# A change to a kernel

A Trainium2 kernel in raw Bass. Each change is traced through the code before it is run; then its result is given, and at the end why.

## The inputs

From the reference program:

~~~python
D_MODEL = 1024
BATCH = 1
SEQ = 512
DEPTH = 2
EPS = 1e-6
MLSTM_HEADS = 4
MLSTM_HEAD_DIM = 128
MLSTM_WIDTH = MLSTM_HEADS * MLSTM_HEAD_DIM
MLSTM_CHUNK = 128
CONV_GROUPS = 4
CONV_CH = D_MODEL // 2
CONV_K = 3
IN0_WIDTH = 4 * MLSTM_WIDTH + 2 * MLSTM_HEADS + 3 * CONV_CH
MIX0_WIDTH = MLSTM_WIDTH + CONV_CH
SB_HEADS = 16
SB_HEAD_DIM = D_MODEL // SB_HEADS
SB_BLOCK = 128
PEER_HEADS = 8
PEER_NKEYS = 128
PEER_EXPERTS = PEER_NKEYS * PEER_NKEYS
PEER_QDIM = 256
PEER_HALF = PEER_QDIM // 2
PEER_TOPK = 16
PEER_TOKEN_BLOCK = 128
kernel_name = "hybrid_mlstm_conv_stickbreak_peer"
_drawn_inputs = setup_inputs
def setup_inputs(seed: int = 0) -> dict:
    key = jax.random.key(seed)
    ks = iter(jax.random.split(key, 40))
    nrm = lambda shape, s: jax.random.normal(next(ks), shape, jnp.float32) * s
    gain = lambda n: 1.0 + 0.02 * jax.random.normal(next(ks), (n,), jnp.float32)
    D = D_MODEL
    inp = {}
    inp["x"] = nrm((BATCH, SEQ, D), 1.0)
    inp["c"] = nrm((BATCH, D), 1.0)
    inp["l0_ada_w"] = nrm((D, 6 * D), 0.2 * D ** -0.5)
    inp["l0_ada_b"] = nrm((6 * D,), 0.01)
    inp["l0_norm_mix"] = gain(D)
    inp["l0_w_in"] = nrm((D, IN0_WIDTH), D ** -0.5)
    inp["l0_b_igate"] = nrm((MLSTM_HEADS,), 0.5)
    inp["l0_b_fgate"] = jnp.linspace(3.0, 6.0, MLSTM_HEADS, dtype=jnp.float32) + nrm((MLSTM_HEADS,), 0.1)
    inp["l0_conv_w"] = nrm((CONV_K, CONV_CH), CONV_K ** -0.5)
    inp["l0_mlstm_norm"] = gain(MLSTM_WIDTH)
    inp["l0_w_out"] = nrm((MIX0_WIDTH, D), MIX0_WIDTH ** -0.5)
    inp["l0_norm_ffn"] = gain(D)
    inp["l0_peer_wq"] = nrm((D, PEER_HEADS * PEER_QDIM), D ** -0.5)
    inp["l0_peer_k1"] = nrm((PEER_NKEYS, PEER_HALF), PEER_HALF ** -0.5)
    inp["l0_peer_k2"] = nrm((PEER_NKEYS, PEER_HALF), PEER_HALF ** -0.5)
    inp["l0_peer_u"] = nrm((PEER_EXPERTS, D), D ** -0.5)
    inp["l0_peer_v"] = nrm((PEER_EXPERTS, D), PEER_HEADS ** -0.5)
    inp["l1_ada_w"] = nrm((D, 6 * D), 0.2 * D ** -0.5)
    inp["l1_ada_b"] = nrm((6 * D,), 0.01)
    inp["l1_norm_mix"] = gain(D)
    inp["l1_w_qkv"] = nrm((D, 3 * D), D ** -0.5)
    inp["l1_q_norm"] = gain(SB_HEAD_DIM)
    inp["l1_k_norm"] = gain(SB_HEAD_DIM)
    inp["l1_w_out"] = nrm((D, D), D ** -0.5)
    inp["l1_norm_ffn"] = gain(D)
    inp["l1_peer_wq"] = nrm((D, PEER_HEADS * PEER_QDIM), D ** -0.5)
    inp["l1_peer_k1"] = nrm((PEER_NKEYS, PEER_HALF), PEER_HALF ** -0.5)
    inp["l1_peer_k2"] = nrm((PEER_NKEYS, PEER_HALF), PEER_HALF ** -0.5)
    inp["l1_peer_u"] = nrm((PEER_EXPERTS, D), D ** -0.5)
    inp["l1_peer_v"] = nrm((PEER_EXPERTS, D), PEER_HEADS ** -0.5)
    return inp
def setup_inputs(seed=0):
    import zlib
    import numpy as np
    out = dict(_drawn_inputs(seed))
    spreads = {}
    factors = {'l0_b_igate': 43.312,
     'l0_mlstm_norm': 2.868,
     'l1_ada_b': 2.75,
     'l1_norm_mix': 3.281,
     'l1_q_norm': 6.577,
     'l1_k_norm': 6.454,
     'l1_norm_ffn': 10.156}
    for name, (base, spread) in spreads.items():
        noise = np.random.default_rng([zlib.crc32(name.encode()), seed]).standard_normal(out[name].shape)
        drawn = base * np.exp(spread * noise) if base else spread * noise
        out[name] = __import__('jax').numpy.asarray(drawn.astype(out[name].dtype))
    for name, factor in factors.items():
        out[name] = (out[name] * factor).astype(out[name].dtype)
    return out
~~~

## The kernel

This version passes the check below. Parts that the changes do not touch are left out, as marked.

~~~python
from contextlib import ExitStack
import concourse.bass as bass
from concourse import mybir
F32 = mybir.dt.float32
F32R = mybir.dt.float32r
BF16 = mybir.dt.bfloat16
U32 = mybir.dt.uint32
ALU = mybir.AluOpType
ACT = mybir.ActivationFunctionType
AX_X = mybir.AxisListType.X
ds = bass.ds
P = 128
SEQ = 512
D = 1024
DC = D // P
EPS = 1e-6
CH = SEQ // P
# ... lines 18 to 24 left out
KEPT = 4
A_RING = 4
UNIT = 4
# ... lines 28 to 32 left out
PICKS = PH * TOPK
# ... lines 34 to 38 left out
PIECES = 4
# ... lines 40 to 49 left out
Z_HALF = 96
# ... lines 51 to 70 left out
N_OUT = DC
# ... lines 72 to 83 left out
WQ = (WQ0, WQ1)
DENSE = (DENSE0, DENSE1)
OUTP = (OUT0, OUT1)
RING = 4
LEAD = 3
ADA = 6 * DC
def evacuators():
    dense = "a" * NKEYS + "n" * (NKEYS - DC) + "d" * DC
    layer = "d" * N_OUT + "a" * N_WQ + dense
    return "a" * N_IN + layer + "a" * N_QKV + layer
COUNTS = {"scores": N_WQ, "sc": N_WQ, "ranked": N_WQ, "gate_arg": 1, "gate_exp": 1, "ex": 3, "ex_tp": 3,
          "exT": 5, "hot": QUADS, "one": QUADS, "one_lo": QUADS, "gate_lo": 1, "g_mm": QUADS, "g_hi": QUADS, "g_out": QUADS, "stored0": 16 * PIECES * ((STORED + 1) // 2), "stored1": 16 * PIECES * (STORED // 2), "picked": 2,
          "h_rows": 1, "h_copied": 1, "v_row": 16 * PICKS // V_ROWS, "dotted": PICKS, "z_gel": 2,
          "added": PICKS, "acc": DENSE_C - 1, "y_rows": 2 * DENSE_C, "turned": DC,
# ... lines 98 to 110 stand in the diff
QKV_COL = V_COL + V_DOTS
OUT1_COL = QKV_COL + QKV_DOTS
N_ADA = 10 * DC
ADA_SPARE = 4
OUT_FIRST = 3
# ... lines 116 to 119 left out
def emptied(kind, t):
    return EVAC[:t + 1].count(kind)
def build(nc, stream, x_t, c, ada, ada_b, gains, gate_b, conv_w, mnorm, keys, qk_norm, u0, v0, u1, v1, out_t):
# ... lines 123 to 134 left out
    ident = sb("ident", [P, P])
    identb = sb("identb", [P, P], BF16)
    ones = sb("ones", [P, P])
    mean = sb("mean", [P, 1])
    root_mean = sb("root_mean", [P, CH])
# ... lines 140 to 145 left out
    mod = sb("mod", [P, 2, ADA])
    adab = sb("adab", [P, 2, ADA])
    gain = sb("gain", [P, 4, DC])
    scol = sb("scol", [P, 4, DC])
    g1p = sb("g1p", [P, 4, DC])
# ... lines 151 to 162 left out
    w_hi = sb("w_hi", [P, RING, D], F32R)
    w_lo = sb("w_lo", [P, RING, D], F32R)
    xT = sb("xT", [P, DC, SEQ])
    h_hi_at = place[0]
    h_hi = sb("h_hi", [P, DC, SEQ], F32R)
    h_lo_at = place[0]
    h_lo = sb("h_lo", [P, DC, SEQ], F32R)
# ... lines 170 to 174 left out
    ada_first = sb("ada_first", [P, DC, 2, D])
    place[0] = arena + 64 * KB
    sq = sb("sq", [P, 2, SEQ])
    acc = sb("acc", [P, SEQ])
    hw = sb("hw", [P, DC, SEQ])
# ... lines 180 to 294 left out
    banks = ctx.enter_context(nc.psum_tensor("banks", [P, RING, SEQ], F32))
    bank = [banks[:, i, :] for i in range(RING)]
    gbank = [ctx.enter_context(nc.psum_tensor(f"gbank{i}", [P, QUAD, 2, NKEYS], F32)) for i in range(2)]
    misc = [gbank[i // 2][:, 2 * (i % 2):2 * (i % 2) + 2].rearrange("p t n e -> p (t n e)") for i in range(4)]
# ... lines 299 to 305 left out
    def S(name):
        if name not in sems:
            sems[name] = ctx.enter_context(nc.semaphore(name))
        return sems[name]
    landed = [S(f"landed{i}") for i in range(RING)]
    split_hi, split_lo, tile_done = S("split_hi"), S("split_lo"), S("tile_done")
    emptied_sem = {"a": S("emptied_a"), "d": S("emptied_d")}
# ... lines 313 to 316 left out
    def zq(h, j, n):
        b = (bank, misc)[h % 2][min(j, 2)]
        return b[:, 0:P] if j == 3 else b[:, n * P:]
    def obank(h):
        return (bank, misc)[h % 2][3]
# ... lines 322 to 324 left out
    def _(sp_):
        def load(i, s):
            sp_.dma_start(raw[:, s, :], stream[ds(i * RING + s, 1), :, :].rearrange("a p n -> p (a n)")
                          ).then_inc(landed[s], 16)
        def load_x(q):
            rows = slice(2 * q, 2 * q + 2)
# ... lines 331 to 337 stand in the diff
        load_x(1)
        load_first_ada(1)
        load_x(2)
        load_x(3)
        load(0, 0)
# ... lines 343 to 359 left out
        def load_unit(layer, u):
# ... lines 361 to 363 left out
            own = ds((u * UNIT - KEPT) % NKEYS, UNIT)
            sp_.dma_start(gates[:, u % 2, :, :, :], g_dram[layer].rearrange("b p e t -> p b e t")[
                :, :, own, :]).then_inc(S(f"unit{u % 2}"), 16)
            if u * UNIT >= KEPT:
# ... lines 368 to 370 left out
                sp_.dma_start(gin[:, u % 2, :, :], gel_dram[layer].rearrange("e p t -> p e t")[
                    :, own, :]).then_inc(S(f"unit{u % 2}"), 16)
        done = RING
        for layer in range(2):
# ... lines 375 to 390 left out
    def _(pool):
# ... lines 392 to 398 left out
        pool.memset(mean[:], 1.0 / D).then_inc(S("mean_ready"), 1)
# ... lines 400 to 422 left out
        def low(t, off=0):
            s = t % RING
            pool.wait_ge(split_hi, t + 1 + off)
            pool.tensor_tensor(w_lo[:, s, :], raw[:, s, :], w_hi[:, s, :].bitcast(F32),
                               ALU.subtract).then_inc(split_lo, 1)
# ... lines 428 to 447 left out
        def peer(layer):
# ... lines 449 to 459 left out
            pool.wait_ge(tile_done, DENSE[layer] + NKEYS)
# ... lines 461 to 470 left out
    def _(act):
        def high(t, off=0):
            if t >= N_TILES:
                return
            s = t % RING
            act.wait_ge(landed[s], 16 * (t // RING + 1) + off * (16 // RING))
            wait(act, tile_done, t - RING + 1 + off)
            act.activation(w_hi[:, s, :], raw[:, s, :], ACT.Copy).then_inc(split_hi, 1)
# ... lines 479 to 482 left out
        def square(tag, k, x_ready):
            act.wait_ge(*x_ready)
            wait(act, S("norm_acc"), normed(tag, "acc") + k - 1)
            act.activation(sq[:, k % 2, :], xT[:, k, :], ACT.Square).then_inc(S("norm_sq"), 1)
        def ada_load(n):
            b = n % 4
            wait(act, S("ada_used"), n - 3)
            act.dma_start((ada_w, ada_more)[b // 2][:, b % 2, :], ada[2 * DC + n]).then_inc(S(f"ada{b}"), 16)
        def v_ada_load(i):
            act.wait_ge(S("ada_used"), 4 * DC + V_COL + max(i - 1, 0))
            act.dma_start(ada_w[:, i % 2, :], ada[6 * DC + V_COL + i]).then_inc(S(f"ada{i % 2}"), 16)
        def spare_load(tile, col, first, i):
# ... lines 495 to 501 stand in the diff
        for k in range(DC):
            square("n0", k, (S(f"x_landed{k // 2}"), 16))
            if k == 2:
                act.wait_ge(S("const_ready"), 1)
                act.activation(rowsel[:], rowsel_f[:], ACT.Copy)
            if k in (5, 6):
                high(k - 5)
        for t in range(2, RING):
            high(t)
        def norm(tag):
            l, part = SHIFT[tag]
            act.wait_ge(S("norm_var"), normed(tag, "var") + 1)
            act.activation(root_mean[:], root_mean[:], ACT.Sqrt).then_inc(S("norm_std"), 1)
            for k in range(DC):
                act.wait_ge(S("norm_y"), normed(tag, "y") + k + 1)
                act.activation(h_hi[:, k, :], hw[:, k, :], ACT.Identity, bias=mod[:, l, part + k:part + k + 1]
                               ).then_inc(S("norm_hi"), 1)
# ... lines 519 to 521 left out
        def row_log():
# ... lines 523 to 525 left out
            act.activation(t1[:], t1[:], ACT.Ln, bias=1.0).then_inc(S("row_ln"), 1)
# ... lines 527 to 540 left out
        def head_work(h, step, beside=None):
# ... lines 542 to 547 left out
            elif step == 2:
# ... lines 549 to 553 left out
                act.activation(qw[:, h, :], qT[:, h, :], ACT.Square).then_inc(S("hm_sq"), 1)
            elif step == 3:
                act.wait_ge(S("hm_var"), h + 1)
                act.activation(den_w[:, h, :], den_w[:, h, :], ACT.Sqrt).then_inc(S("hm_std"), 1)
        def conv_high(k):
            act.wait_ge(S("conv"), k + 1)
            act.activation(h_hi[:, HEADS + k, :], chT[:, k, :], ACT.Copy).then_inc(S("conv_hi"), 1)
        for m in range(N_IN):
# ... lines 562 to 564 left out
            act.wait_ge(tile_done, t + 1)
# ... lines 566 to 568 left out
            e = emptied_sem["a"]
# ... lines 570 to 587 left out
            if m == ADA_FROM - 1:
                act.wait_ge(S("norm_lo"), normed("n0", "lo") + DC)
# ... lines 590 to 592 left out
            if HEADS_FROM <= m < N_IN - 1:
                head_work(*divmod(m - HEADS_FROM, 4), beside=t + 1 + LEAD if m == N_IN - 2 else None)
        def mixed(h):
            act.wait_ge(S("mix"), h + 1)
            act.activation(h_hi[:, h, :], qT[:, h, :], ACT.Copy).then_inc(S("mix_hi"), 1)
        for k in range(1, HEADS):
            conv_high(k)
        high(OUT0 + LEAD)
        for h in range(HEADS - 1):
# ... lines 602 to 610 stand in the diff
                if m == 0:
                    for i in range(ADA_SPARE):
                        spare_load(ada_out, (0, OUT1_COL)[layer], (0, OUT_DOTS + QKV_DOTS)[layer], i)
                elif layer == 0 and m == 3 or layer and m < 5:
                    for i in range(2):
                        spare_load(ada_out, (0, OUT1_COL)[layer], (0, OUT_DOTS + QKV_DOTS)[layer],
# ... lines 617 to 623 stand in the diff
                               ACT.Copy).then_inc(S("sc"), 1)
            for m in range(N_WQ):
                t = WQ[layer] + m
                high(t + LEAD)
                act.wait_ge(tile_done, t + 1)
                wait(act, S("scores"), past["scores"] + m - 1)
                act.activation(qs[:, m % 2, :], bank[t % RING][:], ACT.Copy
                               ).then_inc(emptied_sem["a"], 1)
# ... lines 632 to 634 left out
            t0 = DENSE[layer]
            stored = [S(f"gel_stored{s}") for s in range(4)]
            def u_tile(n, off=0, quads=()):
                t, s = t0 + n, n % 4
                high(t + LEAD, off)
                for q in quads:
                    gates_high(q)
                act.wait_ge(tile_done, t + 1 + off)
                wait(act, stored[s], past["gel_stored"] + 16 * (n // 4) + off * 4)
                act.activation(gel[:, s, :], bank[t % 2][:, 0:DENSE_T], ACT.Gelu).then_inc(emptied_sem["a"], 1)
                if n < NKEYS - KEPT:
                    act.wait_ge(emptied_sem["a"], emptied("a", t) + off)
# ... lines 647 to 689 left out
            def store_piece(b, i):
                own = slice(i * NKEYS // PIECES, (i + 1) * NKEYS // PIECES)
                act.wait_ge(S("g_out"), past["g_out"] + BATCH_QUADS * (b + 1))
                act.dma_start(g_dram[layer][b][:, own].rearrange("p e t -> p (e t)"),
                              stage[:, b % 2, own, :].rearrange("p e t -> p (e t)")).then_inc(S(f"stored{b % 2}"), 16)
            def a_high(n, off=0):
                x = gel[:, n % 4, :] if n < KEPT else gin[:, n // UNIT % 2, n % UNIT, :]
                act.wait_ge(S("product"), past["product"] + n + 1 + off)
# ... lines 698 to 711 left out
            def gelu_rows(n):
                own = slice(n * Z_HALF, Z_HALF if n == 0 else PICKS)
                act.wait_ge(S("dotted"), past["dotted"] + own.stop)
                act.activation(z[:, own], z[:, own], ACT.Gelu).then_inc(S("z_gel"), 1)
# ... lines 716 to 726 left out
            def summed(c):
                if c < DENSE_C - 1:
                    act.wait_ge(S("acc"), past["acc"] + c + 1)
                else:
                    act.wait_ge(tile_done, t0 + 2 * NKEYS)
# ... lines 732 to 734 left out
            if layer == 0:
                for k in range(DC):
                    square("n1", k, (emptied_sem["d"], emptied("d", t0 + 2 * NKEYS - DC + k)))
# ... lines 738 to 743 left out
        def root(m):
            act.wait_ge(S("qk_var"), m + 1)
            act.activation(qrs[:], qrs[:], ACT.Sqrt).then_inc(S("qk_std"), 1)
# ... lines 747 to 813 left out
        for m in range(DC):
            act.wait_ge(emptied_sem["d"], emptied("d", N_TILES - 1) - DC + m + 1)
            act.dma_start(out_t[:, m, :], xT[:, m, :]).then_inc(S("out_stored"), 16)
    @block.tensor
    def _(pe):
        def tile(t, hi, lo, off=0, ready=None, width=SEQ, more=None):
            b = bank[t % RING]
            pe.wait_ge(split_lo, t + 1 + off)
            if t >= RING:
                k = EVAC[t - RING]
                pe.wait_ge(emptied_sem[k], emptied(k, t - RING) + off)
# ... lines 825 to 835 left out
            mm.then_inc(tile_done, 1)
        def h_tile(t, **kw):
            tile(t, lambda k: h_hi[:, k, :], lambda k: h_lo[:, k, :], **kw)
        def u_tile(t, off=0, ready=None):
            pe.wait_ge(split_lo, t + 1 + off)
            pe.wait_ge(emptied_sem["a"], emptied("a", t - 2) + off)
# ... lines 842 to 850 left out
            mm.then_inc(tile_done, 1)
        def v_tile(layer, v):
# ... lines 853 to 856 left out
            if v == 0:
                pe.wait_ge(emptied_sem["a"], emptied("a", t - 1))
                pe.wait_ge(S("g_out"), past["g_out"] + QUADS)
            hi, lo = w_hi[:, t % RING, :], w_lo[:, t % RING, :]
            for c in range(DENSE_C):
                own = slice(c * P, (c + 1) * P)
# ... lines 863 to 867 left out
                if v == NKEYS - 1 and c < DENSE_C - 1:
                    mm.then_inc(S("acc"), 1)
            mm.then_inc(tile_done, 1)
        def turn_sums(layer):
# ... lines 872 to 874 left out
            for k in range(DC):
                if k >= 4:
                    pe.wait_ge(emptied_sem["d"], emptied("d", DENSE[layer] + 2 * NKEYS - DC + k - 4))
                own = slice(k * P, (k + 1) * P)
# ... lines 879 to 882 left out
        def norm(tag):
            first, out = BY_VECTOR[tag], square_sums_of(tag)
            if first:
                pe.wait_ge(S("norm_acc"), normed(tag, "acc") + first)
                for c in range(CH):
                    pe.matmul(out[:, c:c + 1], acc[:, c * P:(c + 1) * P], mean[:], start=(c == 0), stop=False,
                              skip_group_check=True)
            for k in range(first, DC):
                pe.wait_ge(S("norm_sq"), normed(tag, "sq") + k + 1)
                for c in range(CH):
                    last = pe.matmul(out[:, c:c + 1], sq[:, k % 2, c * P:(c + 1) * P], mean[:],
                                     start=(k == 0 and c == 0), stop=(k == DC - 1), skip_group_check=True)
                last.then_inc(S("norm_acc"), 1)
            if tag == "n0":
                pe.wait_ge(S("const_ready"), 1)
            pe.wait_ge(S("norm_root"), normed(tag, "root") + 1)
            for c in range(CH):
                last = pe.matmul(misc[1][:, c * P:(c + 1) * P], root_mean[:, c:c + 1].to_broadcast([P, P]), ident[:],
                                 start=True, stop=True)
            last.then_inc(S("norm_rstd"), 1)
        def begin(t):
            pe.wait_ge(split_lo, t + 1)
            if t >= RING:
                pe.wait_ge(emptied_sem[EVAC[t - RING]], emptied(EVAC[t - RING], t - RING))
        def highs(t, k, first):
            w = slice(k * P, (k + 1) * P)
            pe.matmul(bank[t % RING][:], w_hi[:, t % RING, w], h_hi[:, k, :], start=first, stop=False)
            pe.matmul(bank[t % RING][:], w_lo[:, t % RING, w], h_hi[:, k, :], start=False, stop=False)
        def lows(t, k, last):
            mm = pe.matmul(bank[t % RING][:], w_hi[:, t % RING, k * P:(k + 1) * P], h_lo[:, k, :], start=False,
# ... lines 913 to 918 stand in the diff
                for k in range(DC):
                    if t == t0:
                        pe.wait_ge(S("norm_hi"), normed(tag, "hi") + k + 1)
                    highs(t, k, k == 0)
            for t in (t0, t0 + 1):
                for k in range(DC):
                    if t == t0:
                        pe.wait_ge(S("norm_lo"), normed(tag, "lo") + k + 1)
                    lows(t, k, k == DC - 1)
        def ring_by_rows(t0, ks, by_rows, hi_ready, lo_ready):
            for n, k in enumerate(ks[:by_rows]):
                hi_ready(k)
                for t in range(t0, t0 + RING):
                    if n == 0:
                        begin(t)
# ... lines 934 to 990 left out
        def in_tiles():
            late = IN0 + RING - 1
            for k in range(DC):
                pe.wait_ge(S("norm_hi"), normed("n0", "hi") + k + 1)
# ... lines 995 to 999 left out
                pe.wait_ge(S("norm_lo"), normed("n0", "lo") + k + 1)
# ... lines 1001 to 1005 left out
        for m in range(N_IN):
# ... lines 1007 to 1028 left out
            if m == HEADS_FROM:
                pe.wait_ge(S("cols"), 3)
                pe.wait_ge(S("row_low"), 1)
                pe.wait_ge(emptied_sem["a"], emptied("a", IN0 + 12))
# ... lines 1033 to 1044 left out
        def out_tiles():
            for k in [*range(HEADS, DC), *range(HEADS)]:
                mixed_high(k)
                for t in range(OUT0, OUT0 + OUT_FIRST):
                    if k == HEADS:
                        begin(t)
                    highs(t, k, k == HEADS)
                mixed_low(k)
# ... lines 1053 to 1063 stand in the diff
                for k in range(CH):
                    last = pe.matmul(misc[m % 2][:, k * P:(k + 1) * P], qs[:, m % 2, k * P:(k + 1) * P],
                                     keysT[:, layer, m % 2, :], start=True, stop=True)
# ... lines 1067 to 1073 stand in the diff
                    scores(m - 1)
            scores(N_WQ - 1)
            t0 = DENSE[layer]
            def turn_h():
                for k in range(DC):
                    out = gbank[1][:].rearrange("p t n e -> p (t n) e")[:, k, :]
                    for n, h in enumerate((h_hi, h_lo)):
                        last = pe.matmul(out, h[:, k, DENSE_T:].bitcast(F32), ident[:], start=(n == 0),
                                         stop=(n == 1))
                last.then_inc(S("h_rows"), 1)
            for n in range(4):
                u_tile(t0 + n)
            turn_h()
            with pe.Fori(0, (U_EARLY - 4) // 4) as i:
                for n in range(4, 8):
                    u_tile(t0 + n, off=i * 4)
# ... lines 1090 to 1126 left out
        def turn_v(k):
            pe.wait_ge(emptied_sem["a"], emptied("a", QKV1 + 2 * DC + k))
# ... lines 1129 to 1135 left out
                first_tiles("n1", QKV1)
# ... lines 1137 to 1146 left out
        def logits(h):
            o, m = HD * (h % 2), h // 2
            for j in range(CH):
# ... lines 1150 to 1153 left out
                last = pe.matmul(zq(h, j, j)[:, 0:P], identb[:], masked[:], start=False, stop=True,
                                 skip_group_check=True)
                if j != 2:
                    last.then_inc(S("z"), 2 if j == 3 else 1)
        def log_weights(h):
            pe.wait_ge(S("sp_hi"), CH * (h + 1))
            pe.wait_ge(S("sp_lo"), CH * (h + 1))
            for j in range(CH):
                for part_ in (sp_hi, sp_lo):
                    last = pe.matmul(zq(h, j, j), negtri_r[:], part_[:, j, j * P:], start=False, stop=True,
                                     skip_group_check=True)
# ... lines 1165 to 1169 left out
        def weighted(h):
# ... lines 1171 to 1174 left out
            for j in range(CH):
                pe.wait_ge(S("att"), CH * h + j + 1)
                last = pe.matmul(obank(h)[o:o + HD, j * P:], av[:, j, h * HD:(h + 1) * HD],
                                 att[:, j, j * P:], start=(j == 0), stop=(j == CH - 1), skip_group_check=True)
            last.then_inc(S("att_out"), 1)
        logits(0)
        for h in range(SB_HEADS):
            if h + 1 < SB_HEADS:
                logits(h + 1)
            if h:
                weighted(h - 1)
# ... lines 1186 to 1192 stand in the diff
    def _(dve):
        links = [0]
        def link(ins):
            links[0] += 1
            ins.then_inc(S("dve_link"), 1)
            dve.wait_ge(S("dve_link"), links[0])
        def ada_dot(row, dst):
            dve.tensor_tensor_reduce(row, row, cvec[:], 1.0, 0.0, ALU.mult, ALU.add, dst).then_inc(S("ada_used"), 1)
        def v_mod_dot(i):
            dve.wait_ge(S(f"ada{i % 2}"), 16 * (DC + i // 2 + 1))
# ... lines 1203 to 1209 stand in the diff
            return dve.tensor_tensor(mod[:, 1, first:end], mod[:, 1, first:end], adab[:, 1, first:end], ALU.add)
        def columns(n, l, part):
            return dve.scalar_tensor_tensor(out=scol[:, n, :], in0=mod[:, l, part + DC:part + 2 * DC], scalar=1.0,
                                     in1=gain[:, n, :], op0=ALU.add, op1=ALU.mult)
        def add_square(tag, k):
            dve.wait_ge(S("norm_sq"), normed(tag, "sq") + k + 1)
            if k == 0:
                dve.tensor_copy(acc[:], sq[:, 0, :]).then_inc(S("norm_acc"), 1)
            else:
                dve.wait_ge(S("norm_acc"), normed(tag, "acc") + k)
                dve.tensor_tensor(acc[:], acc[:], sq[:, k % 2, :], ALU.add).then_inc(S("norm_acc"), 1)
        def first_lows(t):
            dve.wait_ge(split_hi, t + 1)
            dve.tensor_tensor(w_lo[:, t, :], raw[:, t, :], w_hi[:, t, :].bitcast(F32), ALU.subtract
                              ).then_inc(split_lo, 1)
        def root(tag):
            dve.wait_ge(S("norm_acc"), normed(tag, "acc") + DC)
            dve.tensor_scalar(root_mean[:], square_sums_of(tag)[:, 0:CH], EPS, None, ALU.add).then_inc(S("norm_var"), 1)
            if tag == "n0":
                first_lows(2)
            dve.wait_ge(S("norm_std"), normed(tag, "std") + 1)
            dve.reciprocal(root_mean[:], root_mean[:]).then_inc(S("norm_root"), 1)
            if tag == "n0":
                first_lows(3)
            dve.wait_ge(S("norm_rstd"), normed(tag, "rstd") + 1)
        def norm(tag, n):
            l, part = SHIFT[tag]
            for k in range(DC):
                dve.scalar_tensor_tensor(out=hw[:, k, :], in0=xT[:, k, :], scalar=scol[:, n, k:k + 1], in1=misc[1][:],
                                         op0=ALU.mult, op1=ALU.mult).then_inc(S("norm_y"), 1)
            for k in range(DC):
                dve.wait_ge(S("norm_y"), normed(tag, "y") + k + 1)
                dve.wait_ge(S("norm_hi"), normed(tag, "hi") + k + 1)
                dve.scalar_tensor_tensor(out=h_lo[:, k, :], in0=hw[:, k, :], scalar=mod[:, l, part + k:part + k + 1],
                                         in1=h_hi[:, k, :].bitcast(F32), op0=ALU.add, op1=ALU.subtract
                                         ).then_inc(S("norm_lo"), 1)
        def x_update(t, m, n, off=0, width=SEQ):
            dve.wait_ge(tile_done, t + 1 + off)
            if emptied("d", t) > DC:
                dve.wait_ge(emptied_sem["d"], emptied("d", t) - DC + off)
            x = xT[:, m, 0:width]
            dve.scalar_tensor_tensor(out=x, in0=bank[t % RING][:, 0:width], scalar=g1p[:, n, m:m + 1],
# ... lines 1252 to 1258 stand in the diff
            link(last)
        def first_columns(k):
            dve.scalar_tensor_tensor(out=scol[:, 0, k:k + 1], in0=mod[:, 0, DC + k:DC + k + 1],
                                     scalar=gain[:, 0, k:k + 1], in1=gain_b[:, k:k + 1], op0=ALU.mult, op1=ALU.add)
            link(dve.tensor_tensor(mod[:, 0, k:k + 1], mod[:, 0, k:k + 1], adab[:, 0, k:k + 1], ALU.add))
# ... lines 1264 to 1266 left out
        dve.tensor_scalar(qkn[:, 0:1], qkn[:, 0:1], float(HD) ** -0.5, None, ALU.mult)
        link(dve.scalar_tensor_tensor(out=gain_b[:], in0=adab[:, 0, DC:2 * DC], scalar=1.0, in1=gain[:, 0, :],
                                      op0=ALU.add, op1=ALU.mult))
# ... lines 1270 to 1277 left out
        def first_low(k):
            dve.wait_ge(S("norm_hi"), normed("n0", "hi") + k + 1)
            dve.scalar_tensor_tensor(out=h_lo[:, k, :], in0=hw[:, k, :], scalar=mod[:, 0, k:k + 1],
                                     in1=h_hi[:, k, :].bitcast(F32), op0=ALU.add, op1=ALU.subtract
                                     ).then_inc(S("norm_lo"), 1)
        for k in range(DC):
# ... lines 1284 to 1286 left out
            dve.scalar_tensor_tensor(out=hw[:, k, :], in0=xT[:, k, :], scalar=scol[:, 0, k:k + 1], in1=misc[1][:],
                                     op0=ALU.mult, op1=ALU.mult).then_inc(S("norm_y"), 1)
# ... lines 1289 to 1291 left out
        dve.wait_ge(emptied_sem["a"], 1)
# ... lines 1293 to 1322 left out
        dve.tensor_tensor(emrow[:], mrow[:], bsum, ALU.add).then_inc(S("row_m"), 1)
        def first_ada(n):
            b = n % 4
            dve.wait_ge(S(f"ada{b}"), 16 * (n // 4 + 1))
# ... lines 1327 to 1347 left out
        def head_work(h, step):
            w0, w1, w2, hm = pt[:], qw[:, h, :], den_w[:, h, :], qT[:, h, :]
            if step == 0:
# ... lines 1351 to 1362 left out
                dve.tensor_tensor(by_chunk(w0), by_chunk(w0), causal[:].unsqueeze(1).to_broadcast([P, CH, P]),
                                  ALU.mult).then_inc(S("pt"), 1)
            elif step == 1:
                dve.wait_ge(S("iw_mm"), h + 1)
                dve.tensor_tensor(w1, qT[:, h, :], misc[2][:], ALU.mult).then_inc(S("qw"), 1)
# ... lines 1368 to 1377 left out
            elif step == 2:
# ... lines 1379 to 1383 left out
                dve.tensor_tensor(hm, misc[2][:], w2, ALU.mult).then_inc(S("hm"), 1)
            else:
                dve.wait_ge(S("hm"), h + 1)
                dve.wait_ge(S("hm_ss"), h + 1)
                dve.tensor_scalar(w2, misc[3][:], 1.0 / P, EPS, ALU.mult, ALU.add).then_inc(S("hm_var"), 1)
                if h == HEADS - 1:
                    for k in range(HEADS):
                        dve.wait_ge(S("conv_hi"), k + 1)
                        dve.tensor_tensor(h_lo[:, HEADS + k, :], chT[:, k, :], h_hi[:, HEADS + k, :].bitcast(F32),
                                          ALU.subtract).then_inc(S("conv_lo"), 1)
# ... lines 1394 to 1398 left out
        def mix(h):
            dve.wait_ge(emptied_sem["a"], N_IN - HEADS + h + 1)
            dve.scalar_tensor_tensor(out=qT[:, h, :], in0=qT[:, h, :], scalar=mnormc[:, h:h + 1],
                                     in1=oT[:, h, :], op0=ALU.mult, op1=ALU.mult).then_inc(S("mix"), 1)
# ... lines 1403 to 1407 left out
        def convolve(k):
            dve.wait_ge(emptied_sem["a"], 22 + k)
# ... lines 1410 to 1416 left out
            dve.tensor_tensor(y, y, cbT[:, k, :], ALU.mult).then_inc(S("conv"), 1)
# ... lines 1418 to 1428 left out
                convolve(HEADS - 1)
        mix(HEADS - 1)
        mix_low(HEADS - 1)
        dve.wait_ge(S("ada_used"), 4 * DC)
        link(dve.tensor_tensor(mod[:, 0, 2 * DC:], mod[:, 0, 2 * DC:], adab[:, 0, 2 * DC:], ALU.add))
# ... lines 1434 to 1441 stand in the diff
                if layer and m == 5:
                    dve.wait_ge(S("ada_used"), 4 * DC + 5 * DC)
                    link(biased(OUT1_COL, 5 * DC))
                    columns(3, 1, 3 * DC)
                if layer and 1 <= m < N_OUT - 2:
                    for n in range((0, 0, 2, 4, 7, 10)[m], (0, 2, 4, 7, 10, 12)[m]):
                        spare_dot(ada_out, OUT1_COL + n, OUT_DOTS + QKV_DOTS + n)
# ... lines 1449 to 1458 stand in the diff
                dve.tensor_scalar(g1p[:, 3, :], mod[:, 1, 5 * DC:6 * DC], 1.0, None, ALU.add)
            def step(instructions):
                for ins in instructions:
                    last = ins()
                link(last)
# ... lines 1464 to 1470 left out
            def rank(m):
                h, half = m // 2, m % 2
# ... lines 1473 to 1494 left out
            dve.tensor_tensor(ex[:, 2, :, :, :], topv[:], topv[:, :, :, 0:1].to_broadcast([P, CH, PH, TOPK]),
                              ALU.subtract).then_inc(S("gate_arg"), 1)
# ... lines 1497 to 1508 left out
            for half in range(2):
# ... lines 1510 to 1517 left out
                dve.wait_ge(S("ex"), past["ex"] + half + 1)
# ... lines 1519 to 1526 left out
            dve.scalar_tensor_tensor(out=expert[:], in0=last_ex[0], scalar=float(NKEYS), in1=last_ex[1],
                                     op0=ALU.mult, op1=ALU.add).then_inc(S("picked"), 1)
# ... lines 1529 to 1535 left out
            def low(t, off=0):
                s = t % RING
                dve.wait_ge(split_hi, t + 1 + off)
                dve.tensor_tensor(w_lo[:, s, :], raw[:, s, :], w_hi[:, s, :].bitcast(F32),
                                  ALU.subtract).then_inc(split_lo, 1)
# ... lines 1541 to 1566 left out
            def add_row(j):
                if j in (0, Z_HALF):
                    own = slice(j, PICKS if j else Z_HALF)
# ... lines 1570 to 1573 left out
                if j == 0:
                    add = dve.tensor_scalar(fetched[:], row, share[:, 0:1], None, ALU.mult)
                else:
                    dve.wait_ge(S("added"), past["added"] + j)
                    add = dve.scalar_tensor_tensor(out=fetched[:], in0=row, scalar=share[:, j:j + 1], in1=fetched[:],
                                                   op0=ALU.mult, op1=ALU.add)
                add.then_inc(S("added"), 1)
            def product(n, off=0):
                u, j = n // UNIT, n % UNIT
                if j == 0:
                    dve.wait_ge(S(f"unit{u % 2}"), past[f"unit{u % 2}"] + 32 * (u // 2 + 1) - (0 if u % 2 else 16))
                x = gin[:, u % 2, j, :]
                if n < KEPT:
                    dve.wait_ge(emptied_sem["a"], emptied("a", DENSE[layer] + NKEYS - KEPT + n))
                    x = gel[:, n % 4, :]
                if n == 0:
                    dve.wait_ge(S("g_out"), past["g_out"] + QUADS)
                loaded = x[:, 0:REST].rearrange("p (b t) -> p b t", b=STORED)
                dve.tensor_tensor(loaded, loaded, gates[:, u % 2, :, j, :], ALU.mult)
                dve.tensor_tensor(x[:, REST:], x[:, REST:], stage[:, STORED % 2, (n - KEPT) % NKEYS, :],
                                  ALU.mult).then_inc(S("product"), 1)
            def a_low(n, off=0):
                hi, lo = a_hi[:, n % A_RING, :], a_lo[:, n % A_RING, :]
# ... lines 1597 to 1710 left out
def kernel(**inputs):
# ... lines 1712 to 1721 left out
    def col(v, n=D):
# ... lines 1723 to 1754 left out
~~~

## The check

Each version is built for the chip and then run in the instruction-level simulator with its race detector on. The run must end, and the outputs must be finite and agree with the reference within bounds. A version can fail by a data race, a semaphore race, a deadlock, NaN or inf, wrong values, a read of memory that it has not written, or a refusal by the build. The simulator fills memory that was never written with NaN and refuses most reads of bytes that still belong to an earlier tile. The race detector takes semaphore waits and drains, with what follows from them, as order. Queue order serves between TensorE's matmuls and transposes, except in the row-tile case below; on another engine it does not order a compute instruction's write after an earlier compute instruction's read, whatever the distance. It also counts as data races, when nothing orders them, two engines on one PSUM bank and 32-partition quadrant, reads included; two matmuls from different row tiles of one tiling mode into one bank and quadrant; and two Pool instructions in which different Q7 cores both read or both write the same 16 partitions, the cores being counted from each operand's start partition. A wait on an engine's compute instruction covers its earlier compute instructions. Most reads of SBUF or PSUM bytes last written under another tensor's name are refused, padding included.

## Change 1, to the kernel above

~~~diff
--- before.py
+++ after.py
@@ -98,13 +98,20 @@
           "gel_stored": 16 * (NKEYS // 4 - 1), "unit0": 16 * NKEYS // UNIT - 16, "unit1": 16 * NKEYS // UNIT, "product": NKEYS, "a_hi": NKEYS,
           "acted": NKEYS}
 NORMS = ("n0", "f0", "n1", "f1")
+HALVED = ("f0", "f1")
+HALF = SEQ // 2
+HALF_CH = CH // 2
 NORM_COUNTS = {"sq": DC, "acc": DC, "var": 1, "std": 1, "root": 1, "rstd": 1, "y": DC, "hi": DC, "lo": DC}
-BY_VECTOR = {"n0": 0, "f0": DC - 1, "n1": DC // 2, "f1": DC - 1}
+BY_VECTOR = {"n0": 0, "n1": DC // 2}
 SHIFT = {"n0": (0, 0), "f0": (0, 3 * DC), "n1": (1, 0), "f1": (1, 3 * DC)}
 def counted(layer):
     return {name: n * layer for name, n in COUNTS.items()}
 def normed(tag, name):
-    return NORMS.index(tag) * NORM_COUNTS[name]
+    def count(t):
+        if t in HALVED:
+            return DC + 2 if name in ("sq", "acc") else 2 * NORM_COUNTS[name]
+        return NORM_COUNTS[name]
+    return sum(count(t) for t in NORMS[:NORMS.index(tag)])
 LOW_ROW = 32
 OUT_DOTS, V_DOTS, QKV_DOTS = 6, 18, 12
 V_COL = OUT_DOTS
@@ -331,7 +338,7 @@
             sp_.dma_start(xT[:, rows, :], x_t[:, rows, :]).then_inc(S(f"x_landed{q}"), 16)
         def load_first_ada(k):
             sp_.dma_start(ada_first[:, k, :, :], ada[0:2 * DC].rearrange("(s k) p n -> k p s n", s=2)[k]
-                          ).then_inc(S(f"ada_first{k}"), 16)
+                          ).then_inc(S(f"ada_part{k}"), 16)
         sp_.dma_start(cvec[:], c.partition_broadcast(P)).then_inc(S("c_landed"), 16)
         load_first_ada(0)
         load_x(0)
@@ -495,7 +502,7 @@
             if i >= ADA_SPARE:
                 act.wait_ge(S("ada_used"), 4 * DC + col + i - ADA_SPARE + 1)
             b = (first + i) % ADA_SPARE
-            act.dma_start(tile[:, b, :], ada[6 * DC + col + i]).then_inc(S(f"ada_spare{b}"), 16)
+            act.dma_start(tile[:, b, :], ada[6 * DC + col + i]).then_inc(S(f"ada_part{b}"), 16)
         act.wait_ge(S("c_landed"), 16)
         act.activation(cvec[:], cvec[:], ACT.Silu).then_inc(S("silu"), 1)
         act.preload_act_table_set("sqrt_and_others")
@@ -602,9 +609,37 @@
             mixed(h)
         head_work(HEADS - 1, 3)
         mixed(HEADS - 1)
+        def half_square(layer, m, half):
+            own, tag = slice(half * HALF, half * HALF + HALF), f"f{layer}"
+            if half == 0:
+                act.wait_ge(S("x_half"), 2 * layer + m - DC + 3)
+            else:
+                act.wait_ge(emptied_sem["d"], emptied("d", OUTP[layer] + m))
+            act.wait_ge(S("norm_acc"), normed(tag, "acc") + m - 1)
+            act.activation(sq[:, m % 2, own], xT[:, m, own], ACT.Square).then_inc(S("norm_sq"), 1)
+        def half_root(layer, half):
+            own, tag = slice(half * HALF_CH, half * HALF_CH + HALF_CH), f"f{layer}"
+            act.wait_ge(S("norm_var"), normed(tag, "var") + half + 1)
+            act.activation(root_mean[:, own], root_mean[:, own], ACT.Sqrt).then_inc(S("norm_std"), 1)
+        def half_highs(layer, half):
+            own, tag = slice(half * HALF, half * HALF + HALF), f"f{layer}"
+            l, part = SHIFT[tag]
+            for k in range(DC):
+                act.wait_ge(S("norm_y"), normed(tag, "y") + half * DC + k + 1)
+                act.activation(h_hi[:, k, own], hw[:, k, own], ACT.Identity, bias=mod[:, l, part + k:part + k + 1]
+                               ).then_inc(S("norm_hi"), 1)
         def projected_out(layer):
             for m in range(N_OUT):
                 t = OUTP[layer] + m
+                if m == N_OUT - 2:
+                    high(t + LEAD)
+                    half_square(layer, m, 0)
+                    half_square(layer, m + 1, 0)
+                    half_square(layer, m, 1)
+                    half_root(layer, 0)
+                    high(t + 1 + LEAD)
+                    half_square(layer, m + 1, 1)
+                    break
                 if m or layer:
                     high(t + LEAD)
                 square(f"f{layer}", m, (emptied_sem["d"], emptied("d", t)))
@@ -617,7 +652,9 @@
                                    ADA_SPARE + i + (2 * m - 2 if layer else 0))
         def peer(layer):
             past = counted(layer)
-            norm(f"f{layer}")
+            half_highs(layer, 0)
+            half_root(layer, 1)
+            half_highs(layer, 1)
             def scores_out(m):
                 act.wait_ge(S("scores"), past["scores"] + m + 1)
                 act.activation(sc[:, m, :, :], misc[m % 2][:].rearrange("p (c n) -> p c n", c=CH),
@@ -913,6 +950,66 @@
                            stop=last)
             if last:
                 mm.then_inc(tile_done, 1)
+        def ends_and_first(layer):
+            tag, ends, t0 = f"f{layer}", OUTP[layer] + N_OUT - 2, WQ[layer]
+            def own(half):
+                return slice(half * HALF, half * HALF + HALF)
+            def product(t, k, w, h, half, start=False, stop=False):
+                return pe.matmul(bank[t % RING][:, own(half)], w[:, t % RING, k * P:(k + 1) * P], h[:, k, own(half)],
+                                 start=start, stop=stop)
+            def end_half(t, half):
+                for k in range(DC):
+                    product(t, k, w_hi, h_hi, half, start=(k == 0))
+                    product(t, k, w_hi, h_lo, half)
+                    last = product(t, k, w_lo, h_hi, half, stop=(k == DC - 1))
+                last.then_inc(tile_done if half else S("half_done"), 1)
+            def sums_of(half):
+                out, chunks = misc[0], range(half * HALF_CH, half * HALF_CH + HALF_CH)
+                pe.wait_ge(S("norm_acc"), normed(tag, "acc") + DC - 1 + 2 * half)
+                for c in chunks:
+                    pe.matmul(out[:, c:c + 1], acc[:, c * P:(c + 1) * P], mean[:], start=(c == 0), stop=False,
+                              skip_group_check=True)
+                pe.wait_ge(S("norm_sq"), normed(tag, "sq") + DC + 2 * half)
+                for c in chunks:
+                    last = pe.matmul(out[:, c:c + 1], sq[:, 1, c * P:(c + 1) * P], mean[:], start=False, stop=True,
+                                     skip_group_check=True)
+                last.then_inc(S("norm_acc"), 1)
+            def spread(half):
+                pe.wait_ge(S("norm_root"), normed(tag, "root") + half + 1)
+                for c in range(half * HALF_CH, half * HALF_CH + HALF_CH):
+                    last = pe.matmul(misc[1][:, c * P:(c + 1) * P], root_mean[:, c:c + 1].to_broadcast([P, P]), ident[:],
+                                     start=True, stop=True)
+                last.then_inc(S("norm_rstd"), 1)
+            def first_highs(half):
+                for k in range(DC):
+                    pe.wait_ge(S("norm_hi"), normed(tag, "hi") + half * DC + k + 1)
+                    for t in (t0, t0 + 1):
+                        product(t, k, w_hi, h_hi, half, start=(k == 0))
+                        product(t, k, w_lo, h_hi, half)
+            def first_lows(half):
+                for t in (t0, t0 + 1):
+                    for k in range(DC):
+                        if t == t0:
+                            pe.wait_ge(S("norm_lo"), normed(tag, "lo") + half * DC + k + 1)
+                        last = product(t, k, w_hi, h_lo, half, stop=(k == DC - 1))
+                    if half:
+                        last.then_inc(tile_done, 1)
+            begin(ends)
+            end_half(ends, 0)
+            begin(ends + 1)
+            end_half(ends + 1, 0)
+            end_half(ends, 1)
+            sums_of(0)
+            end_half(ends + 1, 1)
+            spread(0)
+            sums_of(1)
+            begin(t0)
+            begin(t0 + 1)
+            first_highs(0)
+            spread(1)
+            first_lows(0)
+            first_highs(1)
+            first_lows(1)
         def first_tiles(tag, t0):
             for t in (t0, t0 + 1):
                 begin(t)
@@ -1053,11 +1150,10 @@
                 for t in range(OUT0, OUT0 + OUT_FIRST):
                     lows(t, k, k == HEADS - 1)
         out_tiles()
-        for m in range(OUT_FIRST, N_OUT):
+        for m in range(OUT_FIRST, N_OUT - 2):
             h_tile(OUT0 + m)
         def peer(layer):
             past = counted(layer)
-            norm(f"f{layer}")
             def scores(m):
                 pe.wait_ge(emptied_sem["a"], emptied("a", WQ[layer] + m))
                 wait(pe, S("sc"), past["sc"] + m - 1)
@@ -1067,7 +1163,7 @@
                 last.then_inc(S("scores"), 1)
             for m in range(N_WQ):
                 if m == 0:
-                    first_tiles(f"f{layer}", WQ[layer])
+                    ends_and_first(layer)
                 elif m >= 2:
                     h_tile(WQ[layer] + m)
                 if m:
@@ -1186,7 +1282,7 @@
             log_weights(h)
         weighted(SB_HEADS - 1)
         pe.wait_ge(S("o_lo"), SB_HEADS)
-        for m in range(N_OUT):
+        for m in range(N_OUT - 2):
             h_tile(OUT1 + m)
         peer(1)
     @block.vector
@@ -1203,7 +1299,7 @@
             ada_dot(ada_w[:, i % 2, :], mod[:, 1, V_COL + i:V_COL + i + 1])
         def spare_dot(tile, col, r):
             b = r % ADA_SPARE
-            dve.wait_ge(S(f"ada_spare{b}"), 16 * (r // ADA_SPARE + 1))
+            dve.wait_ge(S(f"ada_part{b}"), 16 * (r // ADA_SPARE + 2))
             dve.tensor_tensor_reduce(tile[:, b, :], tile[:, b, :], cvec[:], 1.0, 0.0, ALU.mult, ALU.add,
                                      mod[:, 1, col:col + 1]).then_inc(S("ada_used"), 1)
         def biased(first, end):
@@ -1252,7 +1348,7 @@
                                      in1=x, op0=ALU.mult, op1=ALU.add
                                      ).then_inc(emptied_sem["d"], 1)
         def first_dots(k):
-            dve.wait_ge(S(f"ada_first{k}"), 16)
+            dve.wait_ge(S(f"ada_part{k}"), 16)
             for n in range(2):
                 last = dve.tensor_tensor_reduce(ada_first[:, k, n, :], ada_first[:, k, n, :], cvec[:], 1.0, 0.0,
                                                 ALU.mult, ALU.add, mod[:, 0, n * DC + k:n * DC + k + 1])
@@ -1434,8 +1530,47 @@
         columns(1, 0, 3 * DC)
         dve.tensor_scalar(g1p[:, 0, :], mod[:, 0, 2 * DC:3 * DC], 1.0, None, ALU.add)
         link(dve.tensor_scalar(g1p[:, 1, :], mod[:, 0, 5 * DC:6 * DC], 1.0, None, ALU.add))
+        def half_update(layer, m, half):
+            own, t = slice(half * HALF, half * HALF + HALF), OUTP[layer] + m
+            if half == 0:
+                dve.wait_ge(S("half_done"), 2 * layer + m - DC + 3)
+            else:
+                dve.wait_ge(tile_done, t + 1)
+            if emptied("d", t) > DC:
+                dve.wait_ge(emptied_sem["d"], emptied("d", t) - DC)
+            dve.scalar_tensor_tensor(out=xT[:, m, own], in0=bank[t % RING][:, own], scalar=g1p[:, 2 * layer, m:m + 1],
+                                     in1=xT[:, m, own], op0=ALU.mult, op1=ALU.add
+                                     ).then_inc(emptied_sem["d"] if half else S("x_half"), 1)
+        def half_add(layer, half):
+            own = slice(half * HALF, half * HALF + HALF)
+            tag = f"f{layer}"
+            dve.wait_ge(S("norm_sq"), normed(tag, "sq") + DC - 1 + 2 * half)
+            dve.wait_ge(S("norm_acc"), normed(tag, "acc") + DC - 2 + 2 * half)
+            dve.tensor_tensor(acc[:, own], acc[:, own], sq[:, 0, own], ALU.add).then_inc(S("norm_acc"), 1)
+        def half_mean(layer, half):
+            own = slice(half * HALF_CH, half * HALF_CH + HALF_CH)
+            dve.wait_ge(S("norm_acc"), normed(f"f{layer}", "acc") + DC + 2 * half)
+            dve.tensor_scalar(root_mean[:, own], misc[0][:, own], EPS, None, ALU.add).then_inc(S("norm_var"), 1)
+        def half_root(layer, half):
+            own = slice(half * HALF_CH, half * HALF_CH + HALF_CH)
+            dve.wait_ge(S("norm_std"), normed(f"f{layer}", "std") + half + 1)
+            dve.reciprocal(root_mean[:, own], root_mean[:, own]).then_inc(S("norm_root"), 1)
+        def half_scaled(layer, half):
+            own, tag = slice(half * HALF, half * HALF + HALF), f"f{layer}"
+            dve.wait_ge(S("norm_rstd"), normed(tag, "rstd") + half + 1)
+            for k in range(DC):
+                dve.scalar_tensor_tensor(out=hw[:, k, own], in0=xT[:, k, own], scalar=scol[:, 2 * layer + 1, k:k + 1],
+                                         in1=misc[1][:, own], op0=ALU.mult, op1=ALU.mult).then_inc(S("norm_y"), 1)
+        def half_low(layer, half, k):
+            own, tag = slice(half * HALF, half * HALF + HALF), f"f{layer}"
+            l, part = SHIFT[tag]
+            dve.wait_ge(S("norm_y"), normed(tag, "y") + half * DC + k + 1)
+            dve.wait_ge(S("norm_hi"), normed(tag, "hi") + half * DC + k + 1)
+            dve.scalar_tensor_tensor(out=h_lo[:, k, own], in0=hw[:, k, own], scalar=mod[:, l, part + k:part + k + 1],
+                                     in1=h_hi[:, k, own].bitcast(F32), op0=ALU.add, op1=ALU.subtract
+                                     ).then_inc(S("norm_lo"), 1)
         def output(layer):
-            for m in range(N_OUT):
+            for m in range(N_OUT - 2):
                 x_update(OUTP[layer] + m, m, 2 * layer)
                 if m:
                     add_square(f"f{layer}", m - 1)
@@ -1449,10 +1584,26 @@
                 elif layer == 0 and 3 <= m < N_OUT - 2:
                     for n in (2 * m - 6, 2 * m - 5):
                         spare_dot(ada_out, n, n)
-            root(f"f{layer}")
+            add_square(f"f{layer}", N_OUT - 3)
+            half_update(layer, N_OUT - 2, 0)
+            half_add(layer, 0)
+            half_update(layer, N_OUT - 1, 0)
+            half_update(layer, N_OUT - 2, 1)
+            half_mean(layer, 0)
+            half_add(layer, 1)
+            half_root(layer, 0)
+            half_update(layer, N_OUT - 1, 1)
         def peer(layer):
             past = counted(layer)
-            norm(f"f{layer}", 2 * layer + 1)
+            half_scaled(layer, 0)
+            half_mean(layer, 1)
+            half_low(layer, 0, 0)
+            half_root(layer, 1)
+            for k in range(1, DC):
+                half_low(layer, 0, k)
+            half_scaled(layer, 1)
+            for k in range(DC):
+                half_low(layer, 1, k)
             if layer:
                 dve.wait_ge(S("ada_used"), N_ADA)
                 link(biased(5 * DC, 6 * DC))
~~~

### Trace

1. The diff, in order.
- Constants: `HALVED`, `HALF`=256, `HALF_CH`=2; `BY_VECTOR` loses f0 and f1; `normed` gives f-norms DC+2=10 for sq and acc, and doubled counts for the rest.
- SP: `ada_first{k}` becomes `ada_part{k}`. ACT: `ada_spare{b}` becomes `ada_part{b}`.
- ACT: `half_square`, `half_root` and `half_highs` touch `sq`, `root_mean`, `h_hi`, `x_half`, `norm_*`. `projected_out` breaks at m=6.
- PE: `ends_and_first` touches banks of `ends`, `ends+1`, `t0`, `t0+1`, plus misc[0], misc[1], `half_done` and `tile_done`. The `h_tile` loops stop two tiles early.
- DVE: spare threshold rises by 16; `half_update`, `half_add`, `half_mean`, `half_root`, `half_scaled`, `half_low` replace `root` and `norm` for f tags.

2. Do the counts in `normed` match the increments? Squares m=0..5 give 6, and four half squares give 10. For `norm_acc`: `add_square` for k=0..5 gives 6, `half_add(0)` gives 7, `sums_of(0)` gives 8, `half_add(1)` gives 9, `sums_of(1)` gives 10. Each of var, std, root and rstd gets 2, and each of y, hi and lo gets 16. All equal `count(t)`.

3. Can different increments of `norm_acc` meet one wait? `half_add(0)` waits 6. PE `sums_of(0)` waits DC-1=7 and makes 8. `half_add(1)` waits DC=8 and makes 9. PE `sums_of(1)` waits 9 and makes 10. DVE and PE alternate strictly, each behind the other's value. Closed.

4. `sq` reuse. `half_square(6, 0)` waits acc 5, which is the add of square 4, the last reader of slot 0. `half_square(7, 0)` waits acc 6, the add of square 5, slot 1. The second halves use other columns of the same slots, which those waits also cover. `half_add` reads slot 0 after sq 7 (half 0) and sq 9 (half 1), and the ACT order is (6,0), (7,0), (6,1), (7,1). Right.

5. The renamed ada semaphores. `ada_part0` gets 16 from SP's first load, waited by `first_dots` at 16. Spare load r=0 then brings 32, and `spare_dot` waits 16*(0+2)=32. For r=4 it is 48. Slots 2 and 3 need first loads for k=2 and 3; those calls lie in lines left out, though the rearrange gives DC values of k. ACT issues the first spare load after the layer-0 `square` at m=0, which waits on DVE's update, long after DVE's `first_dots`. No conflict appears in printed lines.

6. Is there a deadlock around the split tiles? With layer 0, `end_half(ends,0)` gives `half_done`=1, and DVE `half_update(6,0)` waits 0+6-8+3=1. `end_half(ends+1,0)` gives 2, which m=7 waits for. ACT waits on `x_half` 1 and 2 likewise; layer 1 has 3 and 4. `high(t + LEAD)` = ends+3 precedes the half squares and waits `tile_done` ends, reached by the previous `h_tile`. `high(t + 1 + LEAD)` waits ends+1, given by `end_half(ends,1)`. DVE `half_add(1)` needs square (6,1), which needs DVE's `half_update(6,1)`, earlier on DVE. `spread(0)` needs `half_root(0)`, and ACT's `half_root` comes after square (6,1) only. No cycle.

7. PSUM flags. In `end_half(t,1)` the k=0 start clears the written bits of the whole bank in the quadrants written. The Trainium skill's PSUM page says bits and not data are cleared, so half 0's finished sums remain. In `first_highs(1)`, half 0 is already finished by `first_lows(0)`. In `sums_of(0)` start at c=0 clears the bits; columns 1, then 2 and 3 in `sums_of(1)`, overwrite first and accumulate after. Numerically sound.

8. Now the shared banks between engines. A half tile is 256 fp32 columns, so both halves of `bank[t % RING]` lie in one 2 KiB bank, on all four quadrants. DVE reads it in `half_update(layer, 6, 0)`: `in0=bank[t % RING][:, own]`, columns 0:256, released by `half_done` 1. What holds PE's `end_half(ends, 1)`, which writes columns 256:512 of that bank, until the read is over?

9. PE's lines between are:
`end_half(ends, 0)`, `begin(ends + 1)`, `end_half(ends + 1, 0)`, `end_half(ends, 1)`.
`end_half` contains no wait. `begin(ends+1)` waits `split_lo` ends+2 and the emptied count of tile ends-3. That emptied count is DVE's x_update m=3, before `half_update(6,0)`. `split_lo` for tile ends+1 comes through ACT's `high(ends+1)`, issued at m=4, before any half update. Neither wait follows from `x_half` 1.

10. Does any later wait rescue it? The first PE wait that implies DVE passed `half_update(6,0)` is `sums_of(0)` on `norm_acc`, placed after `end_half(ends,1)`. Too late for that write. Nothing orders DVE's read of columns 0:256 with PE's writes of columns 256:512. The PSUM page says TensorE write and VectorE read in one bank × quadrant collide even at disjoint columns, and asks for semaphore guarding by bank. The 24 matmuls of `end_half(ends+1,0)` give time, not order.

11. The sibling tile: `end_half(ends+1,1)` writes the bank read by `half_update(7,0)`. `sums_of(0)` waits `norm_sq` 8, i.e. square (7,0), which waited `x_half` 2, raised by that very read. Ordered, so only the first end tile is open.

12. misc[0]: DVE `half_mean(0)` reads it, and PE `sums_of(1)` writes after `spread(0)`, which waits `norm_root`, after the mean. Ordered. misc[1]: DVE `half_scaled(0)` reads it; `spread(1)` follows `first_highs(0)`, whose `norm_hi` k=7 wait follows `norm_y` 8. Ordered.

13. `h_hi` overwrite: ACT `half_highs(0)` waits `norm_y`, which waits rstd from `spread(0)`, after `end_half(ends+1,1)` on PE. All earlier readers are done. In `first_highs(1)` PE writes banks t0 and t0+1, whose evacuation waits `tile_done` after `first_lows(1)`; no other engine reads them between.

14. Weighing: counts, written bits, deadlock and the other reuses hold. The open pair is DVE `half_update(layer, N_OUT - 2, 0)` against PE `end_half(ends, 1)`, same bank and quadrants, in both layers, with no wait on `x_half` on PE. It is missing on every schedule, since the order is absent from the code. The results would likely be right numerically, so the forecast is a reported data race on a PSUM bank.

Verdict before the run: it fails with a data race (chance of passing: 7 in 100).

### Result

The version failed with a data race.

~~~text
PsumBankConflict: PSUM bank conflict (core 0): PE WRITE(banks) and the earlier DVE READ(banks) both use PSUM bank 3, partitions 0-31, and nothing orders them: the earlier instruction is DVE instruction #309 and engine PE is only synchronized with DVE instructions through #295.
Prior Instruction I-27314 : DVE TensorScalarPtr wait:S[half_done]>=1 out=[dt.float32@xT_78_set+3072:[[4096, 128], [1, 256]]] in=[dt.float32@banks_set+1536:[[2048, 128], [1, 256]], dt.float32@g1p_64_set+6:[[32, 128], [1, 1]], dt.float32@xT_78_set+3072:[[4096, 128], [1, 256]]] op0=AluOpType.mult reverse0=False op1=AluOpType.add reverse1=False apply_transpose=False is_tensor_scalar_addr=False is_scalar_tensor_tensor=True is_tensor_tensor_scan=False negate_second_output=False  update:S[x_half]++1
Current Instruction I-11332 :  PE Matmult out=[dt.float32@banks_set+1792:[[2048, 128], [1, 256]]] in=[dt.float32r@h_hi_79_set+256:[[4096, 128], [1, 256]], dt.float32r@w_hi_76_set+3072:[[4096, 128], [1, 128]]] start_tensor_calc=True stop_tensor_calc=False tile_size=(128, 128) tile_position=(0, 0) 
~~~

## Trying a fix

Steps 8 to 10 found it: layer 0's `half_update` of tile 6 (DVE #309, `half_done` 1) reads bank 3 from 1536 while `end_half(ends, 1)` writes from 1792, PE being synchronized only through #295. PE must await that read's `x_half`; the sibling tile, by step 11, already is ordered.

~~~diff
--- before.py
+++ after.py
@@ -999,4 +999,5 @@
             begin(ends + 1)
             end_half(ends + 1, 0)
+            pe.wait_ge(S("x_half"), 2 * layer + 1)
             end_half(ends, 1)
             sums_of(0)
~~~

`x_half` reaches 1 in layer 0 and 3 in layer 1 when the offending read completes, so the wait orders both layers' writes. The DVE update needs only `half_done` and work on tiles before `ends`, so no cycle forms. The second `x_half` increment follows the first through ACT's square and `half_add`. The remaining risk is a second fault, in left-out lines or in the half-bank groups, that the early stop hid; the printed reuses look ordered, so passing is likely. Chance of passing: 86 in 100.

The patched version passed the check.

The pass confirms that the wait on `x_half` before `end_half(ends, 1)` closes the reported conflict and that no deadlock or second fault hid behind it; the patched version was not run on a chip. It cures the fault with just the order needed. Given up is the overlap of DVE's first-half read with those matmuls. Moving `end_half(ends, 1)` behind `sums_of(0)` would also order them, but wait for more.

## Why change 1 failed

The rule, in the message and on the Trainium skill's PSUM page, is that two engines on one bank and quadrant need an order, even at disjoint columns.

Before the change, whole tiles protected this bank: `x_update` waited `tile_done`, and the next writer waited `emptied_sem`.

A run on a chip could go wrong whenever the two overlap: the page reports `PSUM_COLLISION` and mostly wrong data for the reader.

The trace in hindsight. Steps 8 to 10 decided it: one bank for both halves, no wait inside `end_half`, and neither wait of `begin(ends+1)` following from `x_half` 1. The message shows layer 0; the same fault in layer 1 is read from the code, and no run shows it. Recounted: `norm_acc` 6, 7, 8, 9, 10; ten squares; `split_lo` ends+2; 24 matmuls. Step 11's order for `ends+1` holds in the code. Step 5 left the first loads of slots 2 and 3 to left-out lines; the patched version's pass supports the renamed semaphores in the simulator, and likewise the halved counts and step 6's finding of no deadlock.

To carry over. When a PSUM tile is split into column halves so that another engine can read the first half early, check by bank and quadrant, not by column, that the matmuls writing the second half wait for that read, directly or through a chain of waits, or go to another bank.
